# A change to a kernel

A Trainium2 kernel in raw Bass. Each change is traced through the code before it is run; then its result is given, and at the end why.

## The inputs

From the reference program:

~~~python
D_MODEL = 1024
BATCH = 1
SEQ = 512
DEPTH = 1
ATTN_HEADS = 8
ATTN_HEAD_DIM = 64
ATTN_V_DIM = 2 * ATTN_HEAD_DIM
ATTN_QBLOCK = 128
LAMBDA_BASE = 0.8
LAMBDA_SCALE = 0.6
LAMBDA_DECAY = 0.3
NUM_BUCKETS = 32
MAX_DISTANCE = 128
SSM_EXPAND = 2
D_INNER = SSM_EXPAND * D_MODEL
SSM_HEAD_DIM = 64
SSM_HEADS = D_INNER // SSM_HEAD_DIM
SSM_GROUPS = 8
SSM_HEADS_PER_GROUP = SSM_HEADS // SSM_GROUPS
D_STATE = 128
CONV_WIDTH = 4
SSM_CHUNK = 128
CONV_DIM = D_INNER + 2 * SSM_GROUPS * D_STATE
N_BRANCHES = 2
N_EXPERTS = 32
TOP_K = 4
D_EXPERT = D_MODEL
SWIGLU_LIMIT = 7.0
SWIGLU_ALPHA = 1.702
MOE_BLOCK = 128
RMS_EPS = 1e-6
SSM_EPS = 1e-5
Q_COLS = ATTN_HEADS * 2 * ATTN_HEAD_DIM
K_COLS = ATTN_HEADS * 2 * ATTN_HEAD_DIM
V_COLS = ATTN_HEADS * ATTN_V_DIM
Z_COLS = D_INNER
XBC_COLS = CONV_DIM
DT_COLS = SSM_HEADS
GATE_COLS = N_BRANCHES * D_MODEL
IN_COLS = Q_COLS + K_COLS + V_COLS + Z_COLS + XBC_COLS + DT_COLS + GATE_COLS
~~~

The reference program's inputs, by name, type and shape:

~~~text
x: float32 [1, 512, 1024]
g_mix: float32 [1, 1024]
w_in: float32 [1, 1024, 11296]
q_norm_g: float32 [1, 64]
k_norm_g: float32 [1, 64]
lambda_q1: float32 [1, 64]
lambda_k1: float32 [1, 64]
lambda_q2: float32 [1, 64]
lambda_k2: float32 [1, 64]
attn_sub_g: float32 [1, 128]
rel_bias: float32 [32, 8]
w_attn_o: float32 [1, 1024, 1024]
conv_w: float32 [1, 4, 4096]
conv_b: float32 [1, 4096]
dt_bias: float32 [1, 32]
a_log: float32 [1, 32]
d_skip: float32 [1, 32]
ssm_norm_g: float32 [1, 2048]
w_ssm_o: float32 [1, 2048, 1024]
w_out: float32 [1, 1024, 1024]
g_ffn: float32 [1, 1024]
w_router: float32 [1, 1024, 32]
b_router: float32 [1, 32]
w1: float32 [1, 32, 1024, 2048]
b1: float32 [1, 32, 2048]
w2: float32 [1, 32, 1024, 1024]
b2: float32 [1, 32, 1024]
~~~

## The kernel

This version passes the check below. Parts that the changes do not touch are left out, as marked.

~~~python
import math
from contextlib import ExitStack
import numpy as np
import concourse.bass as bass
from concourse import mybir
F32 = mybir.dt.float32
F32R = mybir.dt.float32r
I32 = mybir.dt.int32
U32 = mybir.dt.uint32
ALU = mybir.AluOpType
ACT = mybir.ActivationFunctionType
AX = mybir.AxisListType.X
P = 128
D = 1024
T = 512
KT = D // P
NT = T // P
HEADS = 8
# ... lines 19 to 24 left out
PIECES = 9
MRAW, MSPLIT = 3, 3
TILE_PIECES = 5
GRAW, GSPLIT = 2, 2
GSTEP = 2 * TILE_PIECES
GATES = (TILE_PIECES, TILE_PIECES + 1, 0, 1)
FIRST_PIECES = (2, 3, 4, 7, 8, 9, 10, 11)
def piece_count(i, m):
    return m + (3 if isinstance(i, int) and i == 0 and m < TILE_PIECES else 1)
def piece_ahead(i, m):
# ... lines 35 to 40 stand in the diff
E = 32
TOPK = 4
CAP, CS = 128, 64
# ... lines 44 to 48 left out
SMALL_ROWS = [(slice(32 * n, 32 * n + 32), slice(64 * (n % 2), 64 * (n % 2) + 32)) for n in range(4)]
EMPTY = 4096.0
STEP = ((1, 0), (1, 1), (1, 2), (1, 3), (2, 0), (1, 4), (1, 5), (2, 1), (1, 6), (1, 7), (2, 2), (2, 3))
FIRST2, LAST1 = STEP.index((2, 0)), STEP.index((1, 7))
# ... lines 53 to 60 left out
def added(kind, n):
    return sum(2 if k == "C" else 1 for k, _ in ADD_ORDER[:ADD_ORDER.index((kind, n)) + 1])
# ... lines 63 to 70 left out
def down_rows(k):
    o = k // 2 * 2 * P + k % 2
    return slice(o, o + 2 * P - 1, 2)
# ... lines 74 to 95 left out
class Signal:
    def __init__(self, sem, per_step=1, unit=1, base=0):
        self.sem, self.per_step, self.unit = sem, per_step, unit
        self.first = base + (1 if unit == 1 else 0)
    def at(self, step, k):
        assert k > 0 or self.first or not isinstance(step, int) or step > 0
        return step * (self.per_step * self.unit) + (k * self.unit + self.first)
# ... lines 103 to 105 left out
class Again:
    def __init__(self, sem, base):
        self.sem, self.base = sem, base
    def at(self, n):
        return self.base + n
class Chain:
    def __init__(self, sem, per_step=0):
        self.sem, self.per_step, self.base, self.n = sem, per_step, 0, 0
# ... lines 114 to 119 left out
        at = self.base + self.n
# ... lines 121 to 126 left out
class Arena:
    def __init__(self, tensor, size):
        self.t, self.size, self.at = tensor, size, 0
    def reset(self, at=0):
        self.at = at
    def take(self, *shape):
# ... lines 133 to 138 left out
        elif len(shape) == 3:
# ... lines 140 to 148 left out
def decoder_layer(nc, x, small, consts, onehot_rows, gffn, rel_bias, par, w_mix, w_dt, w_tail, w_rt, w1, w2, b12,
                  tok_ids, pads, out):
    with ExitStack() as ctx:
# ... lines 152 to 158 left out
        dist_rows = nc.dram_tensor("dist_rows", (HEADS, GL), F32, kind="Internal").ap()
        bias_rows = nc.dram_tensor("bias_rows", (HEADS, P, 2 * P), F32, kind="Internal").ap()
        y_tok = nc.dram_tensor("y_tok", (T * TOPK, D), F32, kind="Internal").ap()
        y_blocks = y_tok.rearrange("(b r) n -> b r n", b=HEADS)
# ... lines 163 to 170 left out
        keep = sb("keep", [P, 23552])
# ... lines 172 to 182 left out
        ident, tri, after, ones, block_ones = cn("ident"), cn("tri"), cn("after"), cn("ones"), cn("block")
# ... lines 184 to 193 left out
        mraw = loop_mem.take(MRAW, D)
# ... lines 195 to 236 left out
        wm_hi = [parts(f"wm_hi{n}", [P, KT, P], base, at) for n, (base, at) in enumerate(spots)]
        wm_lo = [parts(f"wm_lo{n}", [P, KT, P], base, at + D) for n, (base, at) in enumerate(spots)]
# ... lines 239 to 246 left out
        rms_ready, eps_ready = sem("rms_ready"), sem("eps_ready")
# ... lines 248 to 253 left out
        piece_in = [sig(f"piece_in{n}", PIECES // MRAW, 16) for n in range(MRAW)]
        phi_ready, plo_ready = sig("phi_ready", PIECES), sig("plo_ready", PIECES)
# ... lines 256 to 266 left out
        m0_ready, m0_read = sig("m0_ready", 12), sig("m0_read", 12)
# ... lines 268 to 276 left out
        osq_ready, osum_ready, oroot_ready = sig("osq_ready"), sig("osum_ready"), sig("oroot_ready")
        dve_step, act_step = Chain(sem("dve_step")), Chain(sem("act_step"))
        dve_loop, act_loop = Chain(sem("dve_loop"), DVE_LINKS), Chain(sem("act_loop"), ACT_LINKS)
        graw_in = [sig(f"graw_in{n}", GSTEP // GRAW, 16) for n in range(GRAW)]
        ghi_ready, glo_ready, gpiece_used = (sig("ghi_ready", GSTEP), sig("glo_ready", GSTEP),
                                             sig("gpiece_used", GSTEP))
        mixhi_ready, mixlo_ready = sem("mixhi_ready"), sem("mixlo_ready")
        sigm_ready, attn_out_read, ssm_out_read = sig("sigm_ready", 4), sig("attn_out_read", 2), sig("ssm_out_read", 2)
        merged_ready, mhi_ready, mlo_ready = sig("merged_ready", 2), sig("mhi_ready", 2), sig("mlo_ready", 2)
        gffn_in, wrt_in, b12_in = Again(ident_in, 16), Again(wdt_in, 16), Again(small_in, 16)
        res_ready, wout_used, x1_ready = sem("res_ready"), sem("wout_used"), sem("x1_ready")
        x1T_ready, x1T_read, rstd_ready = Again(hT_banks, 2 * NT), Again(hT_read, 2 * NT), Again(rms_ready, NT)
        gw_ready, x1g_ready, h2_ready = Again(hlo_ready, NT), Again(hhi_ready, 2 * NT), Again(h_ready, NT)
        h2_out = [sem(f"h2_out{t}") for t in range(2)]
        logit_ready, mask_ready, pos_ready = sem("logit_ready"), sem("mask_ready"), sem("pos_ready")
        hot_ready, hot_used, table_ready, slots_ready = (sem("hot_ready"), sem("hot_used"), Again(dtp_ready, 1),
                                                         Again(dtp_read, 1))
        iota_ready, route_consts = Chain(sem("iota_ready")), sem("route_consts")
        total_ready, count_ready, order_ready, rank_ready, blocks_ready = (
            Again(dist_ready, 1), Again(cums_ready, 1), Again(dist_read, 1), Again(dt_ready, 1), Again(a_ready, 1))
# ... lines 297 to 301 left out
        first_in = [Again(consts_in, 64), Again(pick_in, 32), Again(dist_in, 32)]
# ... lines 303 to 315 left out
        fin_in = [Again(x_in[t], 32) for t in range(NT)]
# ... lines 317 to 320 left out
        mix_hi, mix_lo = parts("mix_hi", [P, 3 * KT, T], big_base, 8192), parts("mix_lo", [P, 3 * KT, T], keep_base, 0)
        mixT = keep[:, 0:12288].rearrange("p (a n) -> p a n", a=3 * KT)
        mergedT = keep[:, 12288:16384].rearrange("p (a n) -> p a n", a=KT)
# ... lines 324 to 329 stand in the diff
        wout_spots = [(big_base, 2 * D * k) for k in range(6)] + [(keep_base, 16384), (keep_base, 16384 + 2 * D)]
        wout_hi = [parts(f"wout_hi{k}", [P, D], base, at) for k, (base, at) in enumerate(wout_spots)]
        wout_lo = [parts(f"wout_lo{k}", [P, D], base, at + D) for k, (base, at) in enumerate(wout_spots)]
# ... lines 333 to 337 left out
        x1_buf = keep[:, 0:4096].rearrange("p (a n) -> p a n", a=NT)
# ... lines 339 to 356 left out
        iota_i, mask, before, total = rt.take(NID).bitcast(I32), rt.take(NT, E), rt.take(NT, E), rt.take(E)
# ... lines 358 to 399 left out
        spare_used = [sig("spare_used0"), sig("spare_used1"),
                      Signal(z_ready.sem, base=HEADS * 4), Signal(sigz_ready.sem, base=HEADS * 4)]
        g_idx, s_idx = sb("g_idx", [CAP, 1], I32), sb("s_idx", [P, 1], I32)
        yb_idx, ys_idx = sb("yb_idx", [CAP, 1], I32), sb("ys_idx", [P, 1], I32)
        ybidx_ready, ysidx_ready = (Signal(conv_ready.sem, base=HEADS * 4),
                                      Signal(silu_ready.sem, base=HEADS * 4))
        bias_ready = sem("bias_ready")
        x_rows = x.rearrange("a s d -> (a s) d")
        with nc.Block() as block:
            def piece_of(p):
                return p if p < 3 else (p + 3 if p < 6 else p - 3)
            def steps_of_mixer(eng, body):
                with eng.Fori(0, HEADS - 1) as i:
                    body(i, True)
                body(HEADS - 1, False)
# ... lines 415 to 417 left out
            def _(sp):
                for n in range(GRAW):
                    sp.sem_inc(graw_in[n].sem, 2 * 16)
# ... lines 421 to 428 left out
                sp.dma_start(mraw[:, 0], w_mix[0, 0]).then_inc(piece_in[0].sem, 16)
                sp.dma_start(conv.rearrange("p a b -> p (a b)")[0:32, 0:HEADS], rel_bias).then_inc(dist_in, 16)
                sp.dma_start(conv[0:32, 2, 0:GL], onehot_rows).then_inc(dist_in, 16)
                sp.dma_start(dT.rearrange("p a b -> p (a b)")[:, 0:KT * SSM_H], w_dt).then_inc(wdt_in, 16)
                sp.dma_start(mraw[:, 1], w_mix[0, 1]).then_inc(piece_in[1].sem, 16)
# ... lines 434 to 440 left out
                sp.dma_start(mraw[:, 2], w_mix[0, 2]).then_inc(piece_in[2].sem, 16)
                def load(p):
                    sp.wait_ge(plo_ready.sem, plo_ready.at(0, p - MRAW + 1))
                    sp.dma_start(mraw[:, p % MRAW], w_mix[0, piece_of(p)]).then_inc(piece_in[p % MRAW].sem, 16)
                sp.wait_ge(dist_read, 1)
                sp.dma_start(dist_rows, conv[0:HEADS, 1, 0:GL]).then_inc(dist_out, 16)
# ... lines 447 to 455 left out
                with sp.Fori(0, HEADS - 1) as i:
                    for p in range(PIECES):
                        sp.wait_ge(plo_ready.sem, plo_ready.at(i + 1, p - MRAW + 1))
                        sp.dma_start(mraw[:, p % MRAW], w_mix[bass.ds(i + 1, 1), piece_of(p)].rearrange(
                            "a p n -> (a p) n")).then_inc(piece_in[p % MRAW].sem, 16)
# ... lines 461 to 464 left out
                for p, m in enumerate(GATES):
                    sp.wait_ge(plo_ready.sem, plo_ready.at(HEADS, p - MRAW + 1))
                    sp.dma_start(mraw[:, p % MRAW], w_tail[m]).then_inc(piece_in[p % MRAW].sem, 16)
                sp.dma_start(y_blocks[HEADS - 1], x_rows[0:2 * P, :]).then_inc(y_filled, 16)
                sp.wait_ge(proj_done.sem, proj_done.at(HEADS - 1, 10))
                sp.dma_start(first_raw, w_tail[2]).then_inc(graw_in[0].sem, 16)
                sp.wait_ge(ydiag_ready.sem, ydiag_ready.at(HEADS - 1, 4))
                sp.dma_start(graw[:, 1], w_tail[3]).then_inc(graw_in[1].sem, 16)
            @block.gpsimd
            def _(pool):
# ... lines 475 to 477 left out
                with pool.Fori(0, HEADS) as i:
# ... lines 479 to 490 left out
                    def make_xs(u):
                        pool.wait_ge(m0_read.sem, m0_read.at(i, u + 1))
# ... lines 493 to 509 left out
            def _(act):
                prime(act, sigz_ready, phi_ready, ghi_ready, sigm_ready, mhi_ready, taps_ready, silu_ready, proj_read, root_ready, m0_read, decay_ready, exp_ready, yn_ready,
                      osq_ready, oroot_ready, xh_ready, ah_ready, sl_ready, yrow_ready, xsm_ready, sls_ready, as_ready,
                      yrows_ready)
                act.sem_inc(ghi_ready.sem, len(GATES))
# ... lines 515 to 524 left out
                def high(t):
                    for half in range(2):
                        act.wait_ge(hT_read, 2 * t + half + 1)
                        r = (slice(None), slice(4 * half, 4 * half + 4), slice(t * P, (t + 1) * P))
                        act.activation(h_hi[r], hT[r], ACT.Copy).then_inc(hhi_ready, 1)
                def split(j, p):
                    act.wait_ge(piece_in[p % MRAW].sem, piece_in[p % MRAW].at(j, p // MRAW + 1))
                    apart(act, eps_ready)
                    if p >= 6:
                        act.wait_ge(proj_done.sem, proj_done.at(j, 0))
                        act.activation(vz_hi[:, (p - 6) * D:(p - 5) * D], mraw[:, p % MRAW], ACT.Copy).then_inc(
# ... lines 536 to 539 left out
                    elif not isinstance(j, int) or j > 0:
                        act.wait_ge(proj_done.sem, proj_done.at(j - 1, p + 4))
                    act.activation(wm_hi[p % MSPLIT][:].rearrange("p a b -> p (a b)"), mraw[:, p % MRAW],
                                   ACT.Copy).then_inc(phi_ready.sem, 1)
                def tap(j, n):
# ... lines 545 to 547 left out
                    elif not isinstance(j, int):
# ... lines 549 to 590 left out
                def body(i, more):
# ... lines 592 to 595 left out
                    def squares(n):
# ... lines 597 to 599 left out
                        ch.link(act.activation(qk[:, n], proj_b[n][:], ACT.Copy))
# ... lines 601 to 605 left out
                    def take_vz(t):
# ... lines 607 to 612 left out
                        ch.link(act.activation(vz[:, t], proj_b[t % 2][:, 0:VZ], ACT.Copy))
# ... lines 614 to 617 left out
                    def take_xb(u):
                        act.wait_ge(m0_ready.sem, m0_ready.at(i, u + 1))
                        act.wait_ge(xs_ready.sem, xs_ready.at(i, 0))
                        act.activation(xb[:, u], m0_b[:, 0:3 * P], ACT.Copy).then_inc(m0_read.sem, 1)
# ... lines 622 to 633 left out
                    def take_diff(u, k):
# ... lines 635 to 637 left out
                        act.activation(dT[:, 0:u + 1, u * P:(u + 1) * P], src, ACT.Copy).then_inc(m0_read.sem, 1)
                    def norm_y(u, k):
                        act.wait_ge(y_ready.sem, y_ready.at(i, u + 1))
                        act.wait_ge(m0_ready.sem, m0_ready.at(i, k))
                        ch.link(act.activation(yn[:], ybuf, ACT.Square, accum_out=st[:, 16:17]))
# ... lines 643 to 648 stand in the diff
                        for j in range(2):
                            dst = ssmT[:, bass.ds(i * 2 + j, 1), u * P:(u + 1) * P].rearrange("p a b -> p (a b)")
                            ins = act.activation(dst, m0_b[:, j * P:(j + 1) * P], ACT.Copy,
                                                 scale=par_sb[:, bass.ds(i * NPAR + (20 + j), 1)])
                        ins.then_inc(m0_read.sem, 1)
# ... lines 654 to 699 left out
                    else:
                        act.wait_ge(graw_in[0].sem, graw_in[0].at(0, landed_raw(0, 2)))
# ... lines 702 to 707 stand in the diff
                    if more:
                        tap(i + 1, 2)
                    act.wait_ge(m1_ready.sem, m1_ready.at(i, 8))
# ... lines 711 to 716 stand in the diff
                    take_y(3, 12)
                    if more:
# ... lines 719 to 721 left out
            def _(dve):
                prime(dve, plo_ready, glo_ready, mlo_ready, conv_ready, z_ready, qk_ready, m1_read, logits_ready, max_ready, diff_ready, cbm_ready,
                      mix_ready, y_read, y_ready, attn_out_read, ssm_out_read, merged_ready, xl_ready,
                      al_ready, u_ready, act_ready, us_ready, acts_ready)
                dve.sem_inc(glo_ready.sem, len(GATES))
# ... lines 727 to 743 left out
                def low(t):
                    r = (slice(None), slice(None), slice(t * P, (t + 1) * P))
                    dve.wait_ge(hhi_ready, 2 * (t + 1))
                    dve.tensor_tensor(h_lo[r], hT[r], h_hi[r].bitcast(F32), ALU.subtract).then_inc(hlo_ready, 1)
                def split(j, p):
                    dve.wait_ge(phi_ready.sem, phi_ready.at(j, p + 1))
                    if p >= 6:
                        c = slice((p - 6) * D, (p - 5) * D)
# ... lines 752 to 754 left out
                    dve.tensor_tensor(lo, mraw[:, p % MRAW], hi.bitcast(F32), ALU.subtract).then_inc(plo_ready.sem, 1)
# ... lines 756 to 780 left out
                ch.link(dve.tensor_copy(conv[0:HEADS, 1, 0:GL], s_b[0][0:HEADS, 0:GL]))
                ch.link(dve.tensor_copy(far[:], s_b[1][:, 0:HEADS]))
                dve.memset(conv[0:HEADS, 1, 256:GL], NEG).then_inc(dist_read, 1)
# ... lines 784 to 792 left out
                ch.link(dve.tensor_tensor(eps[:, 2:3], lam_t[:, HD + 1:HD + 2], lam_t[:, HD:HD + 1], ALU.subtract))
# ... lines 794 to 808 left out
                dve.tensor_tensor(aa_lo, a_all[:], aa_hi.bitcast(F32), ALU.subtract).then_inc(after_ready, 1)
# ... lines 810 to 819 left out
                def body(i, more):
# ... lines 821 to 939 left out
                    else:
                        dve.wait_ge(ghi_ready.sem, ghi_ready.at(0, piece_count(0, 2)))
# ... lines 942 to 947 stand in the diff
                                             op1=ALU.mult).then_inc(m1_read.sem, 1)
                    if more:
# ... lines 950 to 954 left out
            def _(pe):
                prime(pe, proj_done, sums_ready, m0_ready, m1_ready, seg_ready, scores_ready, ydiag_ready, osum_ready,
                      gpiece_used, tx_ready, ta_ready, txs_ready, tas_ready)
                pe.sem_inc(gpiece_used.sem, len(GATES))
# ... lines 959 to 969 left out
                rb = conv.rearrange("p a b -> p (a b)")[0:32, 0:HEADS]
                pe.matmul(s_b[0][0:HEADS, 0:GL], rb, conv[0:32, 2, 0:GL], start=True, stop=True)
                pe.matmul(s_b[1][:, 0:HEADS], conv[0:32, 2, 0:1].to_broadcast([32, P]), rb,
# ... lines 973 to 990 left out
                def free_proj(j, use):
                    if isinstance(j, int) and j == HEADS and use >= 2:
                        if use == 2:
                            pe.wait_ge(decay_ready.sem, decay_ready.at(HEADS - 1, 4))
                        else:
                            pe.wait_ge(y_read.sem, y_read.at(HEADS - 1, 4))
                    elif use < 2:
                        pe.wait_ge(proj_read.sem, proj_read.at(j, 0))
                    elif use < 6:
# ... lines 1000 to 1002 left out
                def project(j, n, k0=0, k1=KT):
                    if k0 == 0:
                        free_proj(j, n)
                        pe.wait_ge(plo_ready.sem, plo_ready.at(j, n + 1))
                    hi, lo = wm_hi[n % MSPLIT], wm_lo[n % MSPLIT]
                    to = (*proj_b, seg_b, y_b)[n] if isinstance(j, int) and j == HEADS else proj_b[n % 2]
# ... lines 1009 to 1022 left out
                for n, m in enumerate((tri, after, ones)):
# ... lines 1024 to 1029 left out
                def body(i, more):
                    def project_vz(t):
                        free_proj(i, 6 + t)
                        pe.wait_ge(plo_ready.sem, plo_ready.at(i, PIECES))
# ... lines 1034 to 1040 left out
                    def turn_xb(u):
                        if u == 0:
                            pe.wait_ge(silu_ready.sem, silu_ready.at(i, 3))
                        pe.wait_ge(m0_read.sem, m0_read.at(i, u))
# ... lines 1045 to 1047 left out
                    def sum_squares(n):
                        pe.wait_ge(proj_read.sem, proj_read.at(i, n + 1))
                        if n == 0:
                            pe.wait_ge(oroot_ready.sem, oroot_ready.at(i, 0))
# ... lines 1052 to 1058 left out
                    def scores(u):
# ... lines 1060 to 1064 left out
                        for m in range(2):
                            r = slice(m * HD, (m + 1) * HD)
# ... lines 1067 to 1069 left out
                    def cb(u):
# ... lines 1071 to 1073 left out
                        c = slice(u * P, (u + 1) * P)
# ... lines 1075 to 1092 left out
                    def turn_diff(u, k):
                        pe.wait_ge(diff_ready.sem, diff_ready.at(i, u + 1))
                        pe.wait_ge(m0_read.sem, m0_read.at(i, k))
# ... lines 1096 to 1098 left out
                    def turn_y(u, k):
                        pe.wait_ge(yn_ready.sem, yn_ready.at(i, u + 1))
                        pe.wait_ge(m0_read.sem, m0_read.at(i, k))
# ... lines 1102 to 1146 left out
                    pe.wait_ge(m0_read.sem, m0_read.at(i, 10))
# ... lines 1148 to 1165 left out
            def place_of(j, kind, p):
                if isinstance(j, int) and j == NPAIR:
                    return LAST_ORDER.index((kind, p))
# ... lines 1169 to 1185 left out
            def overflow(eng, head, body, tail=None):
                eng.wait_ge(many_ready, 1)
                many = eng.value_load(blk_exp[0:1, NB:NB + 1], min_val=0, max_val=NOV)
                with eng.If(many > 0):
                    head()
                    with eng.Fori(0, NOV) as o:
                        with eng.If(o < many):
                            body(o)
# ... lines 1194 to 1203 stand in the diff
                for n, m in enumerate(FIRST_PIECES[:-GRAW]):
                    ahead = FIRST_PIECES[n + GRAW]
                    sp.wait_ge(glo_ready.sem, glo_ready.at(0, piece_count(0, m)))
                    sp.dma_start(graw[:, ahead % GRAW], w_tail[ahead]).then_inc(graw_in[ahead % GRAW].sem, 16)
                with sp.Fori(1, KT // 2) as i:
                    for m in range(GSTEP):
                        sp.wait_ge(glo_ready.sem, glo_ready.at(i, m + 1))
                        sp.dma_start(graw[:, m % GRAW], w_tail[bass.ds(i * GSTEP + (m + GRAW), 1)].rearrange(
# ... lines 1212 to 1223 stand in the diff
                sp.dma_start(wrt_sb.rearrange("p a b -> p (a b)"), w_rt).then_inc(wrt_in.sem, 16)
                sp.dma_start(gcol, gffn[0:1, :].rearrange("a (k p) -> p (a k)", p=P),
# ... lines 1226 to 1229 left out
                sp.wait_ge(y_filled, 16 * HEADS)
                sp.wait_ge(glo_ready.sem, glo_ready.at(0, N + KT))
                for n in range(2):
                    r = slice(2 * E * n, 2 * E * n + E)
# ... lines 1234 to 1254 left out
                def freed(j, kind, p):
                    q = place_of(j, kind, p) - RAW
                    if q < 0 and isinstance(j, int) and j == 0:
# ... lines 1258 to 1262 left out
                    elif isinstance(j, int) and j == NPAIR:
# ... lines 1264 to 1270 left out
                    if before[0] == "B" and isinstance(n, int) and n == NPAIR:
# ... lines 1272 to 1281 left out
                def step(j, kind, e1, e2):
                    for p, (m, n) in enumerate(STEP):
# ... lines 1284 to 1318 left out
                def tail_ov():
                    sp.wait_ge(rows_out, 1)
                    for t in range(NT):
                        for h in range(2):
                            k = slice(2 * h, 2 * h + 2)
# ... lines 1324 to 1328 left out
                for t in range(NT):
                    sp.wait_ge(part_ready, tile_added(t))
                    sp.dma_start(out[t * P:(t + 1) * P, :], x1_buf[:, t]).then_inc(out_done, 16)
                sp.wait_ge(out_done, 16 * NT)
            @block.tensor
            def _(pe):
                def piece(i, m, to, x, start, stop):
                    pe.wait_ge(glo_ready.sem, glo_ready.at(i, piece_count(i, m)))
                    hi, lo = g_hi[m % GSPLIT], g_lo[m % GSPLIT]
# ... lines 1338 to 1344 stand in the diff
                                            stop=(stop and k == KT - 1 and w is lo))
                    ins.then_inc(gpiece_used.sem, 1)
                def tile(i, j):
                    m = j * TILE_PIECES
                    if not isinstance(i, int):
# ... lines 1350 to 1362 left out
                def residual(t, between):
                    if t >= 2:
                        pe.wait_ge(x1_ready, 2 * (t - 1))
                    if t == NT - 1:
                        for n in range(2 * KT):
# ... lines 1368 to 1375 left out
                            elif half:
# ... lines 1377 to 1380 left out
                    for k in range(KT):
                        pe.wait_ge(mlo_ready.sem, mlo_ready.at(0, k + 1))
                        pe.wait_ge(glo_ready.sem, glo_ready.at(0, KT * TILE_PIECES + k + 1))
# ... lines 1384 to 1393 left out
                def turn(t):
                    for half in range(2):
# ... lines 1396 to 1398 left out
                        for k in range(4):
                            c = (4 * half + k) * P
                            ins = pe.transpose(bank[4 + half][:, k * P:(k + 1) * P], x1_buf[:, t, c:c + P], ident)
# ... lines 1402 to 1423 left out
                def route(t, k):
                    if k == 1:
                        turn(t)
                    elif k == 3:
                        logits(t)
                    elif k == 5:
                        positions(t)
                    elif k == 7:
# ... lines 1432 to 1446 left out
                def turn_x_b(b):
                    pe.wait_ge(gather_b.sem, gather_b.at(b, 1))
                    for half in range(2):
                        if not isinstance(b, int) or b > 0:
# ... lines 1451 to 1517 left out
                def gate_up_s(s, n):
                    for c in range(4):
                        r = slice(CS * (c % 2), CS * (c % 2 + 1))
# ... lines 1521 to 1591 left out
                def spread_small(n):
                    t, c = n // 2, n % 2
                    r = slice(CS * c, CS * (c + 1))
# ... lines 1595 to 1632 left out
            def _(act):
                def split(i, m):
                    act.wait_ge(proj_done.sem, proj_done.at(HEADS, len(GATES)))
                    act.wait_ge(graw_in[m % GRAW].sem, graw_in[m % GRAW].at(i, landed_raw(i, m)))
                    act.activation(g_hi[m % GSPLIT][:].rearrange("p a b -> p (a b)"), graw[:, m % GRAW],
                                   ACT.Copy).then_inc(ghi_ready.sem, 1)
                def split_out(k, used):
                    of, landed_, n = wout_raw(k)
                    act.wait_ge(gpiece_used.sem, gpiece_used.at(0, used))
                    act.wait_ge(landed_.sem, n)
                    act.activation(wout_hi[k][:], of, ACT.Copy).then_inc(ghi_ready.sem, 1)
                def ahead(i, m):
                    if isinstance(i, int) and i > 0 and m + GSPLIT >= GSTEP:
                        split_out(m + GSPLIT - GSTEP, KT * TILE_PIECES - 3)
                        return
                    act.wait_ge(gpiece_used.sem, gpiece_used.at(i, piece_count(i, m)))
                    n = piece_ahead(i, m)
                    act.wait_ge(graw_in[n % GRAW].sem, graw_in[n % GRAW].at(i, landed_raw(i, n)))
# ... lines 1651 to 1666 stand in the diff
                        for g in range(2):
                            act.wait_ge(attn_out_read.sem if g == 0 else ssm_out_read.sem,
                                        (attn_out_read if g == 0 else ssm_out_read).at(i, j))
                            if isinstance(i, int) and i == 0:
                                of = (seg_b, y_b)[g] if j == 0 else bank[g]
                                act.wait_ge(proj_done.sem, proj_done.at(HEADS, GATES.index(m + g) + 1))
                                act.activation(sg[:, g], of[:], ACT.Sigmoid).then_inc(sigm_ready.sem, 1)
                            else:
                                act.wait_ge(gpiece_used.sem, gpiece_used.at(i, m + g + 1))
                                act.activation(sg[:, g], bank[g][:], ACT.Sigmoid).then_inc(sigm_ready.sem, 1)
                                ahead(i, m + g)
# ... lines 1678 to 1684 stand in the diff
                        r = (slice(None), bass.ds(2 * i + j, 1), slice(None))
                        act.activation(merged_hi[r].rearrange("p a b -> p (a b)"),
                                       mergedT[r].rearrange("p a b -> p (a b)"), ACT.Copy).then_inc(mhi_ready.sem, 1)
                body(0)
                with act.Fori(1, KT // 2 - 1) as i:
# ... lines 1690 to 1697 stand in the diff
                for t in range(NT):
                    act.wait_ge(x1_ready, 2 * (t + 1))
                    ms = st[:, 20 + t:21 + t]
                    ch.link(act.activation(square_out, x1_buf[:, t], ACT.Square, accum_out=ms))
# ... lines 1702 to 1706 left out
                    act.activation(h2, h2, ACT.Copy, scale=ms).then_inc(h2_ready.sem, 1)
                    act.wait_ge(h2_ready.sem, h2_ready.at(t + 1))
                    act.dma_start(h2_rows[t * P:(t + 1) * P, :], h2).then_inc(h2_out[t % 2], 16)
                    if t == 1:
                        act.wait_ge(bias_scaled, 4)
                        for r in (0, 2 * E):
                            act.activation(bias_hl[r:r + E, :], b12_raw[r:r + E, :], ACT.Copy).then_inc(bias_hi_ready, 1)
                ch.end()
                def split_at(u, s, r, count):
                    act.wait_ge(raw_in[r], count * 16)
                    if not isinstance(u, int) or u >= SPLIT:
                        act.wait_ge(b_used, u - SPLIT + 1)
                    act.activation(w_hi[:, s], raw[r], ACT.Copy).then_inc(hi_ready, 1)
# ... lines 1720 to 1723 left out
                def take_x_b(b):
                    for half in range(2):
                        act.wait_ge(tx_ready.sem, tx_ready.at(b, half + 1))
                        act.activation(x_hi[:, 4 * half:4 * half + 4, 0:CAP], turned(half), ACT.Copy).then_inc(
                            xh_ready.sem, 1)
                def take_x_s(b):
                    act.wait_ge(txs_ready.sem, txs_ready.at(b, 1))
                    act.activation(x_s.rearrange("p a b -> p (a b)"), bank[6][:], ACT.Copy).then_inc(xsm_ready.sem, 1)
# ... lines 1732 to 1740 left out
                def take_act_b(b):
                    for half in range(2):
                        act.wait_ge(ta_ready.sem, ta_ready.at(b, half + 1))
                        act.activation(a_hi[:, 4 * half:4 * half + 4, 0:CAP], turned(half), ACT.Copy).then_inc(
                            ah_ready.sem, 1)
                def take_act_s(b):
                    act.wait_ge(tas_ready.sem, tas_ready.at(b, 1))
                    act.activation(a_s.rearrange("p a b -> p (a b)"), bank[7][:], ACT.Copy).then_inc(as_ready.sem, 1)
                def take_y_b(b, stored):
                    act.wait_ge(b_used, b * 12 + 12)
                    if not isinstance(b, int) or b > 0:
                        act.wait_ge(yout_b.sem, yout_b.at(stored, 0))
                    for c in range(2):
                        act.activation(y_rows[:, c * 512:(c + 1) * 512], bank[4 + c][0:CAP], ACT.Copy).then_inc(
                            yrow_ready.sem, 1)
                def take_y_s(b):
                    act.wait_ge(s_used, b * 12 + 12)
                    if not isinstance(b, int) or b > 0:
                        act.wait_ge(yout_s.sem, yout_s.at(b, 0))
                    act.activation(y_s, bank[4][:], ACT.Copy).then_inc(yrows_ready.sem, 1)
                def step_s(j, more):
                    take_act_b(j)
                    if not isinstance(j, int) or j > 0:
# ... lines 1764 to 1784 left out
                for n in range(SPLIT):
                    act.wait_ge(first_in[n].sem, first_in[n].at(16))
                    act.activation(w_hi[:, n], first[n], ACT.Copy).then_inc(hi_ready, 1)
# ... lines 1788 to 1815 left out
            def _(dve):
                def split(i, m):
                    dve.wait_ge(ghi_ready.sem, ghi_ready.at(i, piece_count(i, m)))
                    if isinstance(i, int) and i * GSTEP + m >= KT * TILE_PIECES:
                        k = i * GSTEP + m - KT * TILE_PIECES
                        hi, lo = wout_hi[k][:], wout_lo[k][:]
                    else:
                        hi, lo = (w[m % GSPLIT][:].rearrange("p a b -> p (a b)") for w in (g_hi, g_lo))
                    of = wout_raw(m)[0] if isinstance(i, int) and i == KT // 2 else graw[:, m % GRAW]
# ... lines 1825 to 1839 stand in the diff
                        r = (slice(None), bass.ds(2 * i + j, 1), slice(None))
                        merged = mergedT[r].rearrange("p a b -> p (a b)")
                        if not isinstance(i, int) or i > 0:
                            for n in (0, 1, 2):
                                split(i, m + n + GSPLIT)
                        elif j:
                            split(i, piece_ahead(i, m + 2))
                        dve.wait_ge(gpiece_used.sem, gpiece_used.at(i, piece_count(i, m + 2)))
                        dve.wait_ge(sigm_ready.sem, sigm_ready.at(i, 2 * j + 1))
                        dve.tensor_tensor(L[:, 0], bank[2][:], sg[:, 0], ALU.mult).then_inc(attn_out_read.sem, 1)
# ... lines 1850 to 1856 stand in the diff
                        dve.tensor_tensor(L[:, 1], bank[3][:], sg[:, 1], ALU.mult).then_inc(ssm_out_read.sem, 1)
                        dve.wait_ge(attn_out_read.sem, attn_out_read.at(i, j + 1))
                        dve.wait_ge(ssm_out_read.sem, ssm_out_read.at(i, j + 1))
                        dve.tensor_tensor(merged, L[:, 0], L[:, 1], ALU.add).then_inc(merged_ready.sem, 1)
                        dve.wait_ge(mhi_ready.sem, mhi_ready.at(i, j + 1))
                        dve.tensor_tensor(merged_lo[r].rearrange("p a b -> p (a b)"), merged,
                                          merged_hi[r].rearrange("p a b -> p (a b)").bitcast(F32),
                                          ALU.subtract).then_inc(mlo_ready.sem, 1)
                body(0)
# ... lines 1866 to 1872 stand in the diff
                ch.start(dve)
                iota_e = cn("iota_e")
                mif16 = mif.rearrange("p t k -> p (t k)")
                def residual(t):
                    dve.wait_ge(x_in[t], 32)
                    for half in range(2):
                        dve.wait_ge(res_ready, t + 1 + (half if t == NT - 1 else 0))
                        c = slice(half * 512, (half + 1) * 512)
                        dve.tensor_tensor(x1_buf[:, t, c], bank[2 * (t % 2) + half][:], x1_buf[:, t, c],
# ... lines 1882 to 1889 left out
                def choose(t):
                    n = slice(TOPK * t, TOPK * (t + 1))
# ... lines 1892 to 1906 left out
                    elif t:
                        dve.tensor_tensor(total, before[:, t], mask[:, t], ALU.add).then_inc(total_ready.sem, 1)
                def find_places(t):
                    n = slice(TOPK * t, TOPK * (t + 1))
# ... lines 1911 to 1936 left out
                for t in range(1, NT):
# ... lines 1938 to 1941 left out
                    if t == 1:
                        for n, r in enumerate((0, 2 * E)):
                            dve.wait_ge(bias_hi_ready, 1 + n)
                            dve.tensor_tensor(bias_hl[r + E:r + 2 * E, :], b12_raw[r:r + E, :],
                                          bias_hl[r:r + E, :].bitcast(F32), ALU.subtract).then_inc(bias_ready, 1)
# ... lines 1947 to 1954 left out
                table_out(bank[7][0:CAP, 0:E], slice(0, E), slots_ready.sem)
# ... lines 1956 to 1961 left out
                dve.tensor_tensor(wgt, mv[:, :, 0:TOPK], mv[:, :, 0:1].to_broadcast([P, NT, TOPK]),
                                  ALU.subtract).then_inc(wgt_ready, 1)
# ... lines 1964 to 1966 left out
                for n, (to, of) in enumerate(SMALL_ROWS):
# ... lines 1968 to 1970 left out
                def split_at(u, s, r):
                    dve.wait_ge(hi_ready, u + 1)
                    dve.tensor_tensor(w_lo[:, s], raw[r], w_hi[:, s].bitcast(F32), ALU.subtract).then_inc(lo_ready, 1)
# ... lines 1974 to 1977 left out
                def low(b, hi, lo, ready, done):
                    for half in range(2):
                        k = slice(4 * half, 4 * half + 4)
                        dve.wait_ge(ready.sem, ready.at(b, half + 1))
                        dve.tensor_tensor(lo[:, k, 0:CAP], turned(half), hi[:, k, 0:CAP].bitcast(F32),
                                          ALU.subtract).then_inc(done.sem, 1)
# ... lines 1984 to 2019 left out
                def add_spread(n):
# ... lines 2021 to 2023 left out
                    dve.tensor_tensor(x1_buf[:, t, c], bank[SPREAD[n]][:], x1_buf[:, t, c], ALU.add).then_inc(part_ready, 1)
# ... lines 2025 to 2087 left out
                for n in range(SPLIT):
# ... lines 2089 to 2091 left out
                    dve.tensor_tensor(w_lo[:, n], first[n], w_hi[:, n].bitcast(F32), ALU.subtract).then_inc(lo_ready, 1)
# ... lines 2093 to 2174 left out
            def _(pool):
# ... lines 2176 to 2238 left out
                pool.wait_ge(gpiece_used.sem, gpiece_used.at(KT // 2, 0))
# ... lines 2240 to 2251 left out
                for t in range(NT):
# ... lines 2253 to 2255 left out
                    pool.tensor_tensor(h2_buf[:, t % 2], x1_buf[:, t], gffn_sb, ALU.mult).then_inc(x1g_ready.sem, 1)
# ... lines 2257 to 2375 left out
~~~

## The check

Each version is built for the chip and then run in the instruction-level simulator with its race detector on. The run must end, and the outputs must be finite and agree with the reference within bounds. A version can fail by a data race, a semaphore race, a deadlock, NaN or inf, wrong values, a read of memory that it has not written, or a refusal by the build. The simulator fills memory that was never written with NaN and refuses most reads of bytes that still belong to an earlier tile. The race detector takes semaphore waits and drains, with what follows from them, as order. Queue order serves between TensorE's matmuls and transposes, except in the row-tile case below; on another engine it does not order a compute instruction's write after an earlier compute instruction's read, whatever the distance. It also counts as data races, when nothing orders them, two engines on one PSUM bank and 32-partition quadrant, reads included; two matmuls from different row tiles of one tiling mode into one bank and quadrant; and two Pool instructions in which different Q7 cores both read or both write the same 16 partitions, the cores being counted from each operand's start partition. A wait on an engine's compute instruction covers its earlier compute instructions. Most reads of SBUF or PSUM bytes last written under another tensor's name are refused, padding included.

## Change 1, to the kernel above

~~~diff
--- before.py
+++ after.py
@@ -35,6 +35,8 @@
     if isinstance(i, int) and i == 0:
         return FIRST_PIECES[FIRST_PIECES.index(m) + GSPLIT]
     return m + GSPLIT
+MIX_ORDER = (0, 1, 2, 4, 5, 6, 7, 3, 8, 9, 10, 11)
+MIX_EARLY = 7
 def landed_raw(i, m):
     return m // GRAW + (2 if isinstance(i, int) and i == 0 and m < TILE_PIECES else 1)
 NPAR = 22
@@ -324,6 +326,9 @@
         merged_lo = parts("merged_lo", [P, KT, T], keep_base, 12288)
         merged_hi = parts("merged_hi", [P, KT, T], big_base, 20480)
         graw = keep[:, 20480:20480 + GRAW * D].rearrange("p (s n) -> p s n", s=GRAW)
+        wout_in = (Again(piece_in[0].sem, (HEADS * PIECES // MRAW + 2) * 16),
+                   Again(piece_in[1].sem, (HEADS * PIECES // MRAW + 1) * 16),
+                   Again(piece_in[2].sem, (HEADS * PIECES // MRAW + 1) * 16))
         wout_third, third_in = keep[:, 22528:22528 + D], Again(dist_out, 32)
         g_hi = [parts(f"g_hi{n}", [P, KT, P], keep_base, 16384 + 2 * D * n) for n in range(GSPLIT)]
         g_lo = [parts(f"g_lo{n}", [P, KT, P], keep_base, 16384 + 2 * D * n + D) for n in range(GSPLIT)]
@@ -643,6 +648,10 @@
                         ch.link(act.activation(st[:, 16:17], st[:, 16:17], ACT.Ln, bias=eps[:, 1:2], scale=1.0 / GW))
                         ch.link(act.activation(st[:, 16:17], st[:, 16:17], ACT.Exp, scale=-0.5))
                         act.activation(yn[:], ybuf, ACT.Copy, scale=st[:, 16:17]).then_inc(yn_ready.sem, 1)
+                    def mix_high(a, b):
+                        for n in MIX_ORDER[a:b]:
+                            act.activation(mix_hi[:, 2 * n:2 * n + 2], mixT[:, 2 * n:2 * n + 2], ACT.Copy).then_inc(
+                                mixhi_ready, 1)
                     def take_y(u, k):
                         act.wait_ge(m0_ready.sem, m0_ready.at(i, k))
                         apart(act, eps_ready)
@@ -702,6 +711,8 @@
                         act.wait_ge(proj_done.sem, proj_done.at(i, 10))
                         act.activation(g_hi[0][:].rearrange("p a b -> p (a b)"), first_raw, ACT.Copy).then_inc(
                             ghi_ready.sem, 1)
+                        act.wait_ge(plo_ready.sem, plo_ready.at(HEADS, len(GATES)))
+                        mix_high(0, 3)
                     take_diff(3, 10)
                     take_y(2, 11)
                     norm_y(3, 11)
@@ -711,6 +722,8 @@
                     act.activation(sq[:, 0], m1_b[:], ACT.Square).then_inc(osq_ready.sem, 1)
                     if more:
                         split(i + 1, 5)
+                    else:
+                        mix_high(3, MIX_EARLY)
                     act.wait_ge(osum_ready.sem, osum_ready.at(i, 1))
                     ch.link(act.activation(sq[:, 1], s_b[0][:], ACT.Ln, bias=eps[:, 0:1], scale=1.0 / P))
                     act.activation(sq[:, 1], sq[:, 1], ACT.Exp, scale=-0.5).then_inc(oroot_ready.sem, 1)
@@ -942,6 +955,11 @@
                         dve.tensor_tensor(g_lo[0][:].rearrange("p a b -> p (a b)"), first_raw,
                                           g_hi[0][:].rearrange("p a b -> p (a b)").bitcast(F32),
                                           ALU.subtract).then_inc(glo_ready.sem, 1)
+                        for n, p in enumerate(MIX_ORDER[0:MIX_EARLY]):
+                            rows_ = (slice(None), slice(2 * p, 2 * p + 2))
+                            dve.wait_ge(mixhi_ready, n + 1)
+                            dve.tensor_tensor(mix_lo[rows_], mixT[rows_], mix_hi[rows_].bitcast(F32),
+                                              ALU.subtract).then_inc(mixlo_ready, 1)
                     dve.wait_ge(oroot_ready.sem, oroot_ready.at(i, 1))
                     dve.scalar_tensor_tensor(out=attnT[:, bass.ds(i, 1), :].rearrange("p a b -> p (a b)"),
                                              in0=m1_b[:], scalar=sm("subg"), in1=sq[:, 1], op0=ALU.mult,
@@ -1194,10 +1212,12 @@
                     if tail:
                         tail()
             def wout_raw(k):
-                if k % 3 == 2:
-                    return wout_third, third_in, third_in.at(16 * (k // 3 + 1))
-                n = KT * TILE_PIECES // GRAW + k // 3 + 1
-                return graw[:, k % 3], graw_in[k % 3], graw_in[k % 3].at(0, n)
+                if k == 2:
+                    return wout_third, third_in, third_in.at(16)
+                if 3 <= k < 6:
+                    return x1_buf[:, 6 - k], wout_in[k - 3], wout_in[k - 3].at(16)
+                n = KT * TILE_PIECES // GRAW + k // 6 + 1
+                return graw[:, k % 2], graw_in[k % 2], graw_in[k % 2].at(0, n)
             @block.sync
             def _(sp):
                 sp.wait_ge(m1_read.sem, m1_read.at(HEADS, 0))
@@ -1212,12 +1232,15 @@
                             "a p n -> (a p) n")).then_inc(graw_in[m % GRAW].sem, 16)
                 N = KT * TILE_PIECES
                 for k in range(GRAW, KT):
-                    if k > GRAW:
-                        sp.wait_ge(glo_ready.sem, glo_ready.at(0, N + k - GRAW))
+                    if k == 3:
+                        sp.wait_ge(gpiece_used.sem, gpiece_used.at(0, N - 2))
+                    elif k >= 6:
+                        sp.wait_ge(glo_ready.sem, glo_ready.at(0, N + k - 5))
                     dst, landed_, _n = wout_raw(k)
                     sp.dma_start(dst, w_tail[N + k]).then_inc(landed_.sem, 16)
-                sp.wait_ge(gpiece_used.sem, gpiece_used.at(0, N - 2))
                 for t in range(NT):
+                    if t:
+                        sp.wait_ge(glo_ready.sem, glo_ready.at(0, N + 7 - t))
                     sp.dma_start(x1_buf[:, t], x_rows[t * P:(t + 1) * P, :]).then_inc(x_in[t], 16)
                 sp.wait_ge(gpiece_used.sem, gpiece_used.at(0, N))
                 sp.wait_ge(mlo_ready.sem, mlo_ready.at(0, KT))
@@ -1338,7 +1361,9 @@
                     x_hi_, x_lo_ = (h_hi, h_lo) if x is None else (mix_hi, mix_lo)
                     for k in range(KT):
                         if isinstance(i, int) and m < TILE_PIECES and k % 2 == 0:
-                            pe.wait_ge(mixlo_ready, (x + k) // 2 + 1)
+                            pe.wait_ge(mixlo_ready, MIX_ORDER.index((x + k) // 2) + 1)
+                        if isinstance(i, int) and i == m - 2 == k == 0:
+                            pe.wait_ge(oroot_ready.sem, oroot_ready.at(HEADS, 0))
                         for w, v in ((hi, x_hi_), (hi, x_lo_), (lo, x_hi_)):
                             ins = pe.matmul(bank[to][:], w[:, k], v[:, (x or 0) + k],
                                             start=(start and k == 0 and w is hi and v is x_hi_),
@@ -1651,16 +1676,14 @@
                     act.activation(g_hi[n % GSPLIT][:].rearrange("p a b -> p (a b)"), graw[:, n % GRAW],
                                    ACT.Copy).then_inc(ghi_ready.sem, 1)
                 def split_mix(a, b):
-                    for n in range(a, b):
+                    for n in MIX_ORDER[a:b]:
                         act.activation(mix_hi[:, 2 * n:2 * n + 2], mixT[:, 2 * n:2 * n + 2], ACT.Copy).then_inc(
                             mixhi_ready, 1)
-                act.wait_ge(plo_ready.sem, plo_ready.at(HEADS, len(GATES)))
                 act.wait_ge(m1_read.sem, m1_read.at(HEADS, 0))
-                split_mix(0, KT)
+                split_mix(MIX_EARLY, MIX_EARLY + 1)
                 split(0, 3)
-                split_mix(KT, KT + 2)
+                split_mix(MIX_EARLY + 1, 3 * KT // 2)
                 ahead(0, 2)
-                split_mix(KT + 2, 3 * KT // 2)
                 def body(i):
                     for j in range(2):
                         m = j * TILE_PIECES
@@ -1678,7 +1701,7 @@
                         for n in (3, 4) if isinstance(i, int) and i == j == 0 else (2, 3, 4):
                             ahead(i, m + n)
                         if isinstance(i, int) and i == KT // 2 - 1 and j == 1:
-                            for k in range(2, 6):
+                            for k in range(2, 5):
                                 split_out(k, KT * TILE_PIECES - (3 if k < 4 else 2))
                         act.wait_ge(merged_ready.sem, merged_ready.at(i, j + 1))
                         apart(act, eps_ready)
@@ -1690,8 +1713,8 @@
                     body(i)
                 body(KT // 2 - 1)
                 N = KT * TILE_PIECES
-                for k in range(6, KT):
-                    split_out(k, N)
+                for k in range(5, KT):
+                    split_out(k, N - 2 if k == 5 else N - 1 if k == 6 else N)
                 ch = act_step
                 ch.start(act)
                 act.preload_act_table_set("natural_log_exp_and_others")
@@ -1825,15 +1848,15 @@
                     dve.tensor_tensor(lo, of, hi.bitcast(F32), ALU.subtract).then_inc(glo_ready.sem, 1)
                 def split_mix(a, b):
                     for n in range(a, b):
-                        r = (slice(None), slice(2 * n, 2 * n + 2))
+                        p = MIX_ORDER[n]
+                        r = (slice(None), slice(2 * p, 2 * p + 2))
                         dve.wait_ge(mixhi_ready, n + 1)
                         dve.tensor_tensor(mix_lo[r], mixT[r], mix_hi[r].bitcast(F32), ALU.subtract).then_inc(
                             mixlo_ready, 1)
-                split_mix(0, KT)
+                split_mix(MIX_EARLY, MIX_EARLY + 1)
                 split(0, 3)
-                split_mix(KT, KT + 2)
+                split_mix(MIX_EARLY + 1, 3 * KT // 2)
                 split(0, 4)
-                split_mix(KT + 2, 3 * KT // 2)
                 def body(i):
                     for j in range(2):
                         m = j * TILE_PIECES
@@ -1850,7 +1873,7 @@
                         for n in (3, 4):
                             split(i, piece_ahead(i, m + n))
                         if isinstance(i, int) and i == KT // 2 - 1 and j == 1:
-                            for k in range(2, 6):
+                            for k in range(2, 4):
                                 split(KT // 2, k)
                         dve.wait_ge(gpiece_used.sem, gpiece_used.at(i, piece_count(i, m + 4)))
                         dve.wait_ge(sigm_ready.sem, sigm_ready.at(i, 2 * j + 2))
@@ -1866,7 +1889,7 @@
                 with dve.Fori(1, KT // 2 - 1) as i:
                     body(i)
                 body(KT // 2 - 1)
-                for k in range(6, KT):
+                for k in range(4, KT):
                     split(KT // 2, k)
                 dve.wait_ge(route_consts, 1)
                 ch = dve_step
~~~

### Trace

1. The hunks in order.
   - `MIX_ORDER` and `MIX_EARLY = 7` are new.
   - `wout_in` puts three counts on the `piece_in` semaphores.
   - ACT gains `mix_high(0, 3)` and `mix_high(3, 7)` in the last head. DVE gains seven `mix_lo` subtractions there.
   - `wout_raw` moves raw pieces 3, 4 and 5 to `x1_buf` rows 3, 2 and 1. Pieces 6 and 7 go to `graw`.
   - SP's waits for the wout and x loads change.
   - PE's `mixlo_ready` index goes through `MIX_ORDER`, and an `oroot_ready` wait is added.
   - The ACT and DVE `split_mix` calls, and the placing of `split_out`/`split` for k = 2..7, change.

2. Is `MIX_ORDER` a permutation with matching counts? It holds 0,1,2,4,5,6,7,3,8,9,10,11: twelve distinct pairs. ACT issues positions 0-2, 3-6, then 7, then 8-11. DVE issues 0-6, 7, 8-11, waiting `mixhi_ready` n+1. The last count is 12 on both. PE waits `MIX_ORDER.index(pair) + 1`: pair 0 gives 1, pair 3 gives 8, pair 4 gives 4, pair 11 gives 12. DVE increments in that same order, so each count means its pair.

3. Are the early pairs final? `attnT` is indexed by `bass.ds(i, 1)` and `ssmT` by `i * 2 + j`, which fits slices 0-7 and 8-23 of `mixT`. Their definitions are left out. Pairs 0,1,2 are then heads 0-5 of attention, and pair 3 holds head 7, still to come. Pairs 4-7 are ssm heads 0-3. ACT's wait on `plo_ready.at(HEADS, 4)` is a DVE increment of the last head, so DVE's writes for heads 0-5 are covered. The ssm slices were written by ACT itself with `m0_read` increments. PE waits on these, and ACT later waits on `m0_ready` and `m1_ready`, so that order closes through PE.

4. DVE writes `mix_lo` at keep 0, the bytes of `mixT`. Does it overwrite before ACT reads? `dve.wait_ge(mixhi_ready, n + 1)` precedes each pair. Later writes in the head go to attention slice 7 and ssm slices 14-15 of `ssmT`, that is pairs 3 and 11, neither of them early. Closed.

5. Where does `mix_hi` land? It starts at big 8192, 512 words a slice. Positions 0-2 write 8192..11264, exactly 3072 words, the size of `mraw`. Pairs 4-7 write 12288..16384. The loop arena's placement is left out. If `mraw` stands there, its last reader is DVE's gate split. The `plo_ready` wait, moved along with the early block, covers that. The loop buffers under 12288..16384 and the place of `first_raw` cannot be settled from the printed lines. The second batch at least sits behind `m1_ready.at(i, 8)`, late in the head.

6. Can the moved `plo_ready` wait hang? ACT needs four gate splits by DVE before `take_diff(3, 10)`. After this point ACT prints no gate split, and its old wait came with none between, so its four lie earlier. DVE's fourth is in left-out lines. No printed line puts it behind ACT's `take_diff(3)`. Next, DVE waits `mixhi_ready` 7 before `oroot_ready`. ACT makes the seventh before its `osum_ready` wait, and the `osq_ready` that this needs is already incremented. No cycle there.

7. PSUM: formerly the first mix piece implied `m1_read.at(HEADS, 0)`. Now `piece(0, 2)` may start into its bank sooner. ACT's Ln reads `s_b[0]` late. The new line `pe.wait_ge(oroot_ready.sem, oroot_ready.at(HEADS, 0))` needs 9: one priming plus eight heads. Python's chain `i == m - 2 == k == 0` holds just for i=0, m=2, k=0. The Exp that increments comes after the linked Ln, so the read is over. Piece 2 then needs position 8 at k=6, which follows `m1_read`. Pieces 3 and 4 come after that on PE's queue, so bank 3 is also behind the whole head. `m1_b` is a separate name whose bank assignment is left out; the wait chosen fits bank 2 being `s_b[0]`.

8. `wout_in` counts: 8*9//3 = 24 loads per ring in the heads. Gates p=0..3 add two to ring 0 and one to each of rings 1 and 2. Bases (24+2)*16, (24+1)*16 and (24+1)*16 agree, and `.at(16)` is one more DMA. ACT waited for every earlier load of those rings, so no earlier increment is open. `third_in.at(16)` is the one remaining use. For k=0,1: n = 20+0+1 = 21. For k=6,7: n = 22. Ring 0 before piece 40 counted 20 with its priming of two, so 21 and 22 fit.

9. Destinations: `x1_buf` is keep 0..4096, the attention slices 0-7 of `mix_lo`. SP waits `gpiece_used.at(0, N - 2)` = pieces 0..37 done. The last tile is pieces 35-39, and 37 is its attention piece. So rows 3, 2 and 1 are free before k=3,4,5 land. Row 0 for x at t=0 rests on the same wait.

10. Are the x loads over raw pieces ordered? t=1 waits `glo_ready` N+6, so k=5 (row 1) is split. t=2 waits N+5, k=4 (row 2). t=3 waits N+4, k=3 (row 3). DVE's low split itself waits for ACT's high one, so both readers are done. For k=6, `glo_ready` N+1 frees `graw[0]`; for k=7, N+2 frees `graw[1]`.

11. Targets of the splits: k=4,5 write big 8192..12288, the attention slices of `mix_hi`. Both wait N-2, so piece 37 is done. k=6 writes keep 16384.., that is `g_hi[0]`/`g_lo[0]`, last used by piece 38; its wait N-1 means 0..38 done. k=7 takes slot 1, piece 39, wait N. k=2,3 go to big 4096..8192 with N-3 as earlier, past the gate pieces 35 and 36 that read h.

12. Deadlock at the tail: ACT order is k=0,1,2,3,4, merged_hi, 5,6,7. DVE order is 0,1,2,3, bank 3 product, merged, mlo, 4..7. ACT's k=3 and k=4 need SP's loads, behind PE piece 37. That piece needs splits done before and DVE's bank 2 product of the previous tile. SP's k=4 and k=5 follow without waits. SP's k=6 needs DVE's k=0. PE pieces 38 and 39 need `glo_ready` for themselves, issued before wout. ACT's k=5 comes after `mhi_ready`, and DVE's k=5 follows it. No cycle. In the opening, `ahead(0, 2)` needs PE piece 2, which needs positions 1-4 and 8 only, all issued before it.

13. The weighing: semaphore counts, slot reuse and order all agree on the printed lines. The riskiest access is the early `mix_hi` write over loop memory. For the first three pairs it is closed by `plo_ready.at(HEADS, len(GATES))` as far as `mraw` goes. For the next four the deciding layout is left out. The forecast is a pass, with a race over loop memory as the remaining risk.

Verdict before the run: it passes the check (chance of passing: 71 in 100).

### Result

The version failed with a data race.

~~~text
RaceCondition: Single-core race (core 0)
READ(keep) without proper synchronization with prior op WRITE(keep) which is Activation instruction #742, but this READ is only synchronized with Activation instructions through #741.
Prior Instruction I-1251 : ACT Activation wait:S[eps_ready]>=1 out=[dt.float32@keep_set+11648:[[23552, 128], [1, 128]]] in=[dt.float32@bank4_set:[[512, 128], [1, 128]], 0, dt.float32@par_sb_set+174:[[176, 128], [1, 1]], 0] func=ActivationFunctionType.Copy 
Current Instruction I-5763 : ACT Activation out=[dt.float32r@mix_hi_62_set+11264:[[12288, 128], [1, 1024]]] in=[dt.float32@keep_set+11264:[[23552, 128], [1, 1024]], 0, 1, 0] func=ActivationFunctionType.Copy  update:S[mixhi_ready]++1
~~~

## Trying a fix

The current READ, I-5763, takes `keep` from 11264, that is slices 22 and 23 of `mixT`: ACT's `mix_hi` copy of pair 11. The prior WRITE, ACT #742 at 11648 = 11264 + 3 * 128, is the first copy of `take_y(3, 12)` in head 7. The wait `m1_read.at(HEADS, 0)` reaches ACT only through the Exp of `oroot_ready`, issued before that `take_y`. Formerly `ahead(0, 2)` preceded pair 11, and its `gpiece_used` wait led back through `mixlo_ready` and `mixhi_ready` to copies issued after `take_y`. The line `split_mix(MIX_EARLY + 1, 3 * KT // 2)` moved pair 11 ahead of it. A repair must order both copies of `take_y(3, 12)` before pair 11; the second increments `m0_read`, so its final count does this while keeping the new order.

~~~diff
--- before.py
+++ after.py
@@ -1683,4 +1683,5 @@
                 split_mix(MIX_EARLY, MIX_EARLY + 1)
                 split(0, 3)
+                act.wait_ge(m0_read.sem, m0_read.at(HEADS, 0))
                 split_mix(MIX_EARLY + 1, 3 * KT // 2)
                 ahead(0, 2)
~~~

`m0_read.at(HEADS, 0)` is 8 * 12 + 1 = 97, the priming and twelve increments in each of eight heads. The last comes from the second copy of `take_y(3, 12)` and covers #742 before it. Those copies are already issued, so the wait cannot close a cycle. Pair 3 rests on `m1_read`, and the early pairs on earlier heads. The remaining risk is a second fault hidden behind this one, likely in the moved wout loads, whose counts agree above. Chance of passing: 85 in 100.

The patched version passed the check.

The pass confirms that one wait on `m0_read` closes the reported race; the patched version was not run on a chip. It cures the fault, and every early copy of the change stays. Standing before the whole second `split_mix`, it also holds back pairs 8 to 10, which do not need it. It could stand directly before pair 11, or pair 11 could go back behind `ahead(0, 2)`; neither was run.

## Why change 1 failed

The rule comes from the check: on ACT, only waits and drains, with what follows from them, order a read after an earlier write.

The Trainium skill's VectorE page says that a same-engine read-after-write can be stale, measured on adjacent operations. Here other ACT instructions stand between, so harm on a chip is unclear.

The trace in hindsight. Step 3 checked only the early pairs and said of the ssm slices that the order "closes through PE". No step asked the same of `split_mix(MIX_EARLY + 1, 3 * KT // 2)`, which now holds pair 11 and stands before `ahead(0, 2)`. Step 4 had even named pair 11 as written late in the head, but used that only to clear the early pairs.

Following `m1_read.at(HEADS, 0)` backward would have shown the gap. Step 13's statement that order agrees on the printed lines was therefore false.

Step 12 is wrong on what piece 2 needs: its own `mixlo_ready` waits are for 1, 2, 3 and 8, and the count of 8 takes in all of the first eight positions. Its conclusion of no cycle does not depend on this. The risk that step 13 ranked first, loop memory under the early `mix_hi`, is not what the message reports, and the patched version keeps those early writes and passes.

To carry over. When a change moves an engine's read of its own output ahead of a wait or a drain, follow each remaining wait back to the last instruction it covers on that engine. Compare that with the last writer of the bytes, here `take_y(3, 12)` against the Exp before it.
